# A change to a kernel

A Trainium2 kernel in raw Bass. Each change is traced through the code before it is run; then its result is given, and at the end why.

## The inputs

From the reference program:

~~~python
D_MODEL = 1024
BATCH = 1
SEQ = 1024
DEPTH = 1
DEC_BATCH = 8
DEC_SEQ = 1
PAST_LEN = 8192
PAGE_SIZE = 128
HEAD_DIM = 64
DSA_GROUPS = ((128, 1), (512, 4), (2048, 16))
DSA_HG = 4
DSA_NG = len(DSA_GROUPS)
DSA_HEADS = DSA_HG * DSA_NG
DSA_OUT = DSA_HG * HEAD_DIM
MLA_HEADS = 8
MLA_NOPE = 64
MLA_ROPE = 32
MLA_V = 64
MLA_Q_LORA = 384
MLA_KV_LORA = 256
MLA_ROW = MLA_KV_LORA + MLA_ROPE
MLA_OUT = MLA_HEADS * MLA_V
MLA_SCALE = (MLA_NOPE + MLA_ROPE) ** -0.5
ROPE_THETA = 10000.0
MEM_TOKENS = 256
MEM_HEADS = 4
MEM_HEAD_DIM = 64
MEM_WIDTH = MEM_HEADS * MEM_HEAD_DIM
D_FF = 4 * D_MODEL
REL_BUCKETS = 32
REL_MAX_DIST = 2048
EPS = 1e-6
Q_BLOCK = 128
IN_SIZES = (DSA_HEADS * HEAD_DIM,) * 3 + (MLA_Q_LORA, MLA_KV_LORA, MLA_ROPE, D_MODEL, D_MODEL)
IN_WIDTH = sum(IN_SIZES)
kernel_name = 'hybrid_dilated_mla_memory_decoder_step'
~~~

The reference program's inputs, by name, type and shape:

~~~text
x_prompt: float32 [1, 1024, 1024]
x_sample: float32 [8, 1, 1024]
mem_prompt: float32 [1, 256, 1024]
cache_dsa_w128: float32 [1, 8, 128, 2, 4, 64]
cache_dsa_w512: float32 [1, 8, 512, 2, 4, 64]
cache_dsa_w2048: float32 [1, 8, 2048, 2, 4, 64]
cache_mla: float32 [1, 640, 128, 288]
cache_mem_kv: float32 [1, 8, 256, 2, 4, 64]
page_table: int32 [8, 64]
rel_bias: float32 [32, 12]
g_mix: float32 [1, 1024]
w_in: float32 [1, 1024, 5024]
g_q: float32 [1, 384]
w_uq: float32 [1, 384, 768]
g_kv: float32 [1, 256]
w_uk: float32 [1, 256, 8, 64]
w_uv: float32 [1, 256, 8, 64]
w_pa: float32 [1, 256, 1024]
w_pb: float32 [1, 512, 1024]
w_o: float32 [1, 1024, 1024]
g_cross: float32 [1, 1024]
g_mem: float32 [1, 1024]
w_cq: float32 [1, 1024, 256]
w_ckv: float32 [1, 1024, 512]
w_co: float32 [1, 256, 1024]
g_mlp: float32 [1, 1024]
w_up: float32 [1, 1024, 4096]
w_down: float32 [1, 4096, 1024]
g_final: float32 [1024]
~~~

## The kernel

This version passes the check below. Parts that the changes do not touch are left out, as marked.

~~~python
from contextlib import ExitStack
import numpy as np
import concourse.bass as bass
from concourse import mybir
F32 = mybir.dt.float32
F32R = mybir.dt.float32r
I32 = mybir.dt.int32
ALU = mybir.AluOpType
ACT = mybir.ActivationFunctionType
AX_X = mybir.AxisListType.X
AX_XY = mybir.AxisListType.XY
P = 128
D = 1024
KD = D // P
SEQ = 1024
NB = 8
T = SEQ + NB
NT = 3
TC = T // NT
QT = SEQ // P
# ... lines 21 to 24 left out
NG = 3
HG = 4
HD = 64
TAPS = 128
GW = HG * HD
DSA_W = NG * GW
VROW = 3 * P - 1
# ... lines 32 to 34 left out
H = 8
# ... lines 36 to 38 left out
MLA_SCALE = (NOPE + ROPE) ** -0.5
# ... lines 40 to 49 left out
CG = 3
# ... lines 51 to 55 left out
MT = MEM // P
# ... lines 57 to 61 left out
QKV_CH = OFF_CQ // P
LAT_CH = (QL + KL) // P
C_ID, C_SWAP, C_CAUSAL, C_HM, C_E = 0, P, 2 * P, 3 * P, 3 * P + 8
C_FLIP = C_E + 8
C_W = C_FLIP + P
def sub(a, *dims):
    return bass.AP(tensor=a.tensor, offset=a.offset, ap=[list(a.ap[0])] + [list(d) for d in dims])
# ... lines 69 to 84 left out
        self.eng, self.sem, self.n = eng, sem, 0
# ... lines 86 to 111 left out
def stage_dsa(nc, ins, outs, dsa, upper, top, sem, sb, ps, mats, ones, qkvT, oaT, obT, rel_scr, rec_scr, s_out,
# ... lines 113 to 115 left out
    ident = mats[:, C_ID:C_ID + P]
# ... lines 117 to 126 left out
    HB = NB // 2
# ... lines 128 to 136 left out
        def _(pe):
            for c in range(QKV_CH):
                last = nc.tensor.transpose(ps[0:NB, 2 + c // 4, (c % 4) * P:(c % 4 + 1) * P],
                                           qkvT[:, c, SEQ:T], ident)
            last.then_inc(s_turned, 1)
        @block.gpsimd
        def _(pool):
            nc.gpsimd.memset(q_two[:].bitcast(F32), 0.0).then_inc(s_parts, 1)
            nc.gpsimd.tensor_tensor(pick_b[:], mats[0:LO + NB, C_ID:C_ID + NB], mats[0:LO + NB, C_ID + LO:C_ID + LO + NB],
                                    ALU.add).then_inc(s_parts, 1)
        @block.vector
        def _(dve):
            dve.wait_ge(s_turned, 1)
            flat = ps[0:NB, 2:7, :].rearrange("p b n -> p (b n)")
            nc.vector.tensor_copy(skv[:].rearrange("p a n -> p (a n)"), flat[:, 0:3 * DSA_W]).then_inc(s_copied, 1)
            dve.wait_ge(s_parts, 2)
            nc.vector.tensor_copy(q_two[0:NB, :], flat[:, 0:DSA_W]).then_inc(s_parts, 1)
            dve.wait_ge(s_parts, 3)
            nc.vector.tensor_tensor(q_two[LO:LO + NB, :], flat[:, 0:DSA_W], q_two[0:NB, :].bitcast(F32), ALU.subtract)
        @block.sync
        def _(sp):
            for f in range(2):
                load_taps(sp, f, 0)
            sp.wait_ge(s_copied, 1)
            for g, (w, _d) in enumerate(GROUPS):
                for which in range(2):
                    sp.dma_start(outs[f"s_dsa_w{w}"][0, :, w - 1, which].rearrange("b h d -> b (h d)"),
                                 skv[:, 1 + which, g * GW:(g + 1) * GW]).then_inc(s_kept, 16)
    with ExitStack() as st:
        NK = 4
        ROWS = NB * HG
# ... lines 168 to 171 left out
        stat = sb(st, "s_stat", [ROWS, 4])
# ... lines 173 to 187 left out
            def _(sp):
                for b in range(NB):
                    a = rel_scr[0:1, P - 1:P]
                    src = bass.AP(tensor=a.tensor, offset=a.offset, ap=[[VROW, HG], [HG * VROW, NG], [1, TAPS + 1]])
                    sp.dma_start(sbias[b * HG:(b + 1) * HG], src).then_inc(bias_in, 16)
                for f in range(2):
                    sp.wait_ge(k_used, (f + 1) * HB)
                    load_taps(sp, f, 1)
                sp.wait_ge(s_kept, 16 * 2 * NG)
            @block.gpsimd
            def _(pool):
                nc.gpsimd.memset(pd[:], 0.0).then_inc(cleared, 1)
# ... lines 200 to 250 left out
            def _(act):
                act.wait_ge(maxed, 1)
                nc.scalar.activation(sfull[:].rearrange("p g n -> p (g n)"), sfull[:].rearrange("p g n -> p (g n)"),
                                     ACT.Exp, bias=stat[:, 1:2], accum_out=stat[:, 2:3]).then_inc(s_exp, 1)
# ... lines 255 to 318 left out
        return bass.AP(tensor=a.tensor, offset=a.offset, ap=[[1, P], [VROW, HG], [1, n]])
    with ExitStack() as st:
        kst = sb(st, "kst", [P, 2, GW])
        turned, copied, k_copied = sem("kv_turned"), sem("kv_copied"), sem("k_copied_out")
# ... lines 323 to 326 left out
        def rows_of(g, i, which):
            w, d = GROUPS[g]
            buf = outs[f"p_dsa_w{w}"][0, 0][:, which].rearrange("r h d -> r (h d)")
            if g == 0:
                return buf
            if g == 1:
                return buf.rearrange("(n r) f -> r n f", r=d)[i // 2]
            return buf.rearrange("(n r) f -> r n f", r=d // 2)[i]
# ... lines 335 to 359 left out
            def _(act):
                for u in range(NUN):
                    act.wait_ge(turned, u + 1)
                    nc.scalar.activation(vtok[:, u, :], ps[:, u % 2, 256:512], ACT.Copy).then_inc(copied, 1)
                for g in range(2):
                    act.wait_ge(flipped, 2 * g + 2)
                    nc.scalar.activation(tab01[:, g].rearrange("p h n -> p (h n)"),
                                         ps[:, 2 + 2 * g:4 + 2 * g, :].rearrange("p a n -> p (a n)"), ACT.Copy)
                act.wait_ge(flipped, 5)
                nc.scalar.activation(tab2[:].rearrange("p h n -> p (h n)"), ps[:, 6, :], ACT.Copy)
            @block.vector
            def _(dve):
                for n, u in enumerate(kunits):
                    dve.wait_ge(turned, u + 1)
                    if n >= 2:
                        dve.wait_ge(k_stored[n % 2], n // 2 * 16)
                    nc.vector.tensor_copy(kst[:, n % 2, :], ps[:, 6 + n % 2, 0:GW]).then_inc(k_copied, 1)
# ... lines 377 to 399 left out
        maxed, probs, turned = sem("dsa_maxed"), sem("dsa_probs"), sem("dsa_turned")
        pt_a, pt_v, summed, moved = sem("dsa_pt_a"), sem("dsa_pt_v"), sem("dsa_summed"), sem("dsa_moved")
        with nc.Block() as block:
            @block.sync
            def _(sp):
                for u, (g, i, q, _prev, d) in enumerate(units):
                    sp.wait_ge(probs, u + 1)
                    if g == 0:
                        dst = rec_scr[i * P:(i + 1) * P, g, :]
                    elif g == 1:
                        dst = rec_scr[:, g, :].rearrange("(n r) f -> r n f", r=d)[i // 2, (i % 2) * P:(i % 2 + 1) * P]
                    else:
                        dst = rec_scr[:, g, :].rearrange("(n r) f -> r n f", r=d // 2)[i]
                    sp.dma_start(dst, rec[:, u, :]).then_inc(rec_out, 16)
# ... lines 414 to 523 left out
def stage_mla(nc, ins, outs, top, sem, sb, ps, mats, ones, gq, gkv, latT, lat, obT, part_scr, s_copy, end_phase,
              s_out, n_out,
              ident_n, eps, oaT, rec_scr, merge, qkvT, dsa, upper, row_of, sub_row):
    ident = mats[:, C_ID:C_ID + P]
# ... lines 528 to 532 left out
    BH = NB * H
# ... lines 534 to 549 left out
    sq = take([P, 3, T])
# ... lines 551 to 569 left out
    squared, added, sums, rooted, inverted = (sem("lat_squared"), sem("lat_added"), sem("lat_sums"), sem("lat_rooted"),
                                              sem("lat_inverted"))
# ... lines 572 to 574 left out
    made, drained = sem("slot_made"), sem("slot_drained")
# ... lines 576 to 587 left out
    with nc.Block() as block, nc.allow_non_contiguous_dma(reason="weights as they lie"):
# ... lines 589 to 613 left out
            def token_sums(a, squares):
                for i, lo in enumerate(tiles9):
                    last = nc.tensor.matmul(ps[:, 7 - a, i:i + 1], squares[:, lo:lo + P], ones[:, 0:1],
                                            start=True, stop=True, skip_group_check=True)
                last.then_inc(sums, 1)
# ... lines 619 to 739 left out
        def _(pool):
            nc.gpsimd.memset(qs[:], 0.0).then_inc(qs_zeroed, 1)
            n = 0
            for r, (f, g) in enumerate(rounds):
                if g:
                    pool.wait_ge(scaled, r + 1)
                    if n:
                        pool.wait_ge(w_added, n)
                    o = oaT[:, :, f * HC:(f + 1) * HC]
                    nc.gpsimd.tensor_tensor(o, o, o_of[g][:, :, f * HC:(f + 1) * HC], ALU.add).then_inc(w_added, 1)
                    n += 1
# ... lines 751 to 841 left out
        stat = sb(st, "mla_stat", [P, 4, 4])
# ... lines 843 to 845 left out
        inverted = sem("mla_inverted")
        turned = [sem("mla_turned_lo"), sem("mla_turned_hi")]
# ... lines 848 to 856 left out
            def _(sp):
                for j in range(UNIT):
                    t = ins["page_table"][0:1, j * UPB:j * UPB + 1]
                    sp.dma_start(row_of[j * SUB:(j + 1) * SUB, :].rearrange("s (b v) -> s b v", b=NB),
                                 bass.AP(tensor=t.tensor, offset=t.offset, ap=[[0, SUB], [NPAGES, NB], [1, UPB]])
                                 ).then_inc(tab_in, 16)
                for g, (w, _d) in enumerate(GROUPS):
                    src, dst = ins[f"cache_dsa_w{w}"][0], outs[f"s_dsa_w{w}"][0]
                    for b in range(NB):
                        sp.dma_start(dst[b, 0:w - 1].rearrange("r k h d -> (r k h d)"),
                                     src[b, 1:w].rearrange("r k h d -> (r k h d)")).then_inc(s_copy, 16)
# ... lines 868 to 1056 left out
    with ExitStack() as st:
# ... lines 1058 to 1068 left out
        turned, used = ([sem(f"smla_{x}{k}") for k in range(CG)] for x in ("rt_turned", "rt_used"))
# ... lines 1070 to 1083 left out
        with nc.Block() as block:
# ... lines 1085 to 1101 left out
            def _(pool):
                for u in range(1, NU):
                    if u >= UPB:
                        pool.wait_ge(valued, u - (UPB - 1))
                    pool.indirect_dma_start(
                        rows[u % UPB][:].rearrange("p n f -> p (n f)"), None, cache_rows,
                        bass.IndirectOffsetOnAxis(ap=row_of[:, u:u + 1], axis=0)).then_inc(landed[u % UPB], 16)
            @block.tensor
            def _(pe):
# ... lines 1111 to 1147 left out
                def unit(u, v):
                    first = isinstance(u, int) and u == 0
# ... lines 1150 to 1163 left out
            def _(act):
# ... lines 1165 to 1168 left out
                def exp(u):
# ... lines 1170 to 1172 left out
                    nc.scalar.activation(pr[half[s]].rearrange("p n i t -> p i n t"),
                                         ps[half[s], 0:4, 0:JN * SQ].rearrange("p i (n t) -> p i n t", n=JN), ACT.Exp,
                                         bias=negm[half[s], s:s + 1], scale=MLA_SCALE,
# ... lines 1176 to 1197 left out
            def _(dve):
                def turn(u, k):
                    v, n = u % UPB, CB // CG
                    if k == 0:
                        rows_in(dve, u // UPB, v)
                    at_least(dve, used[k], u)
                    nc.vector.transpose(rt[:, k * n:(k + 1) * n],
                                        rows[v][:, :, k * n * SQ:(k + 1) * n * SQ].rearrange("p n (c f) -> p c n f", c=n)
                                        ).then_inc(turned[k], 1)
# ... lines 1207 to 1225 left out
    with ExitStack() as st:
# ... lines 1227 to 1232 left out
        stat = sb(st, "mm_stat", [BH, 4])
# ... lines 1234 to 1240 left out
        shifted, weighed, done, turned = sem("mm_shifted"), sem("mm_weighed"), sem("mm_done"), sem("mm_turned")
        copied, unlat = sem("mm_copied"), sem("mm_unlat")
        with nc.Block() as block:
            @block.tensor
            def _(pe):
# ... lines 1246 to 1248 left out
                nc.tensor.transpose(ps[0:BH, 0, KL:ROW], qsc[0:ROPE, 2, :], ident_n(ROPE)).then_inc(q_turned, 1)
# ... lines 1250 to 1258 left out
                last.then_inc(turned, 1)
                pe.wait_ge(copied, 1)
# ... lines 1261 to 1266 left out
            def _(act):
                act.wait_ge(shifted, 1)
                nc.scalar.activation(w[:], m[:], ACT.Exp, bias=stat[:, 1:2], scale=MLA_SCALE).then_inc(weighed, 1)
            @block.vector
            def _(dve):
# ... lines 1272 to 1288 left out
                link(nc.vector.tensor_reduce(stat[:, 0:1], m[:], AX_X, ALU.max))
                nc.vector.tensor_scalar(stat[:, 1:2], stat[:, 0:1], -MLA_SCALE, None, ALU.mult).then_inc(shifted, 1)
# ... lines 1291 to 1293 left out
                link(nc.vector.tensor_reduce(stat[:, 2:3], wl[:], AX_X, ALU.add))
                link(nc.vector.reciprocal(stat[:, 3:4], stat[:, 2:3]))
                link(nc.vector.tensor_scalar(wn[:], w[:], stat[:, 3:4], None, ALU.mult))
                nc.vector.tensor_tensor(diag[:], sub(mats[0:BH, C_ID:C_ID + 1], [0, PARTS + 1 - HALF], [1, BH]),
# ... lines 1298 to 1305 left out
                dve.wait_ge(turned, 1)
                nc.vector.tensor_copy(olS[:], ps[:, 1:3, 0:BH]).then_inc(copied, 1)
                dve.wait_ge(unlat, 1)
                for odd in range(2):
                    nc.vector.tensor_copy(obT[VD * odd:VD * odd + VD, :, SEQ:T],
# ... lines 1311 to 1317 stand in the diff
    h_in = sem("h_in")
    def banks(s):
        return ps[:, 3 * s:3 * s + 3, 0:TC]
    def pieces(a):
        return a.rearrange("p (a t) -> p a t", a=NT)
    with ExitStack() as mg:
        mT = sb(mg, "mergedT", [P, KD, T])
        xnl = sb(mg, "gates_xn_lo", [P, KD, T], F32R)
        raw = sb(mg, "gate_w", [P, 2, KD, P])
        w_o = ins["w_o"][0].rearrange("(k p) n -> p k n", p=P)
        wo_landed = [sem("wo_landed0"), sem("wo_landed1")]
        with ExitStack() as st:
# ... lines 1330 to 1334 left out
            rstd = sb(st, "gates_rstd", [P, T])
# ... lines 1336 to 1341 left out
            w_in = ins["w_in"][0].rearrange("(k p) n -> p k n", p=P)
            w_pa = ins["w_pa"][0].rearrange("(k p) n -> p k n", p=P)
            w_pb = ins["w_pb"][0].rearrange("(k p) n -> p k n", p=P)
            with nc.Block() as block:
                @block.sync
                def _(sp):
                    def step(i):
                        for j, (off, w, kc) in enumerate(((OFF_GA, w_pa, 2), (OFF_GB, w_pb, 4))):
# ... lines 1350 to 1353 left out
                            sp.dma_start(raw[:, j], w_in[:, :, at(i * P + off, P)]).then_inc(landed[j], 16)
                    step(0)
                    sp.dma_start(rstd[:], rstd_scr).then_inc(rstd_in, 16)
                    with sp.Fori(1, KD) as i:
                        step(i)
                    for j in range(2):
                        sp.wait_ge(lo_made[j], KD)
                        sp.dma_start(raw[:, j], w_o[:, :, j * P:(j + 1) * P]).then_inc(wo_landed[j], 16)
                    sp.wait_ge(h_in, 16)
                @block.gpsimd
                def _(pool):
                    for k in range(KD):
                        pool.dma_start(xnl[:, k, :], xnl_scr[:, k, :]).then_inc(xnl_in[k], 16)
                    pool.dma_start(hT[:], x_scr).then_inc(h_in, 16)
                    pool.wait_ge(h_in, 16)
                @block.tensor
                def _(pe):
# ... lines 1371 to 1378 left out
                    def branch_product(i, j):
                        at_least(pe, w_in_p[j], i * 16 + 16)
                        at_least(pe, prod_read, i * 2 + j)
                        src, kc = (oaT, 2) if j == 0 else (obT, 4)
# ... lines 1383 to 1448 left out
        with ExitStack() as st:
# ... lines 1450 to 1455 left out
            summed = sem("h_summed")
            ssum, sq = oaT[:, 0], obT[:, 0:2]
            with nc.Block() as block:
                @block.sync
                def _(sp):
                    for c in range(2, KD):
                        s = c % 2
                        sp.wait_ge(lo_made[s], c // 2)
                        sp.dma_start(raw[:, s], w_o[:, :, c * P:(c + 1) * P]).then_inc(landed[s], 16)
# ... lines 1465 to 1503 left out
                    def add_square(c):
                        dve.wait_ge(squared, c + 1)
                        if c >= 2:
                            dve.wait_ge(summed, c - 1)
                        nc.vector.tensor_tensor(ssum, ssum, sq[:, c % 2], ALU.add).then_inc(summed, 1)
# ... lines 1509 to 1532 left out
    with ExitStack() as ca:
        rstd = oaT[:, 1]
# ... lines 1535 to 1558 left out
                def _(sp):
                    w_cq = ins["w_cq"][0].rearrange("(k p) n -> p k n", p=P)
                    sp.dma_start(wcq[:, :, 0:P], w_cq[:, :, 0:P]).then_inc(wcq_in[0], 16)
                    sp.dma_start(mem[:], ins["mem_prompt"][0].rearrange("(t p) d -> p t d", p=P)).then_inc(mem_in, 16)
                    sp.dma_start(wcq[:, :, P:GW], w_cq[:, :, P:GW]).then_inc(wcq_in[1], 16)
                    sp.dma_start(wkv[:], ins["w_ckv"][0].rearrange("(k p) n -> p k n", p=P)).then_inc(w_in, 16)
                    sp.wait_ge(kv_copied, MT)
                    sp.dma_start(outs["p_mem_kv"][0, 0].rearrange("(t p) a h d -> p t (a h d)", p=P), mkv[:]).then_inc(s_out, 16)
                    n_out[0] += 1
# ... lines 1568 to 1664 left out
        with ExitStack() as st:
            ROWS = NB * HG
            LO = 32
            HB = NB // 2
# ... lines 1669 to 1702 left out
            with nc.Block() as block:
                @block.sync
                def _(sp):
                    sp.dma_start(wco[:], ins["w_co"][0].rearrange("(k p) n -> p k n", p=P)).then_inc(wco_in, 16)
                    for b in range(NB):
                        sp.dma_start(kvt[:, b], ins["cache_mem_kv"][0, b].rearrange("(t p) a h d -> p t (a h d)", p=P)).then_inc(kv_in[b], 16)
                @block.gpsimd
                def _(pool):
                    nc.gpsimd.memset(q_two[:].bitcast(F32), 0.0).then_inc(s_set, 1)
                    nc.gpsimd.tensor_tensor(pick_b[:], mats[0:LO + NB, C_ID:C_ID + NB], mats[0:LO + NB, C_ID + LO:C_ID + LO + NB],
                                            ALU.add).then_inc(s_set, 1)
                    nc.gpsimd.memset(ptk[:], 0.0).then_inc(s_set, 1)
# ... lines 1715 to 1725 left out
                    def turn(u):
                        pe.wait_ge(normed, u + 1)
                        if u >= 1:
                            pe.wait_ge(pt_a, u)
                            pe.wait_ge(pt_v, u)
                        for h in range(HG):
                            for k in range(MT):
                                last = nc.tensor.transpose(ps[:, 4 + h // 2, ((h % 2) * MT + k) * P:((h % 2) * MT + k + 1) * P],
                                                           pr[:, u % 2, h, k * P:(k + 1) * P], ident)
                        last.then_inc(turned, 1)
# ... lines 1736 to 1812 left out
                def _(act):
# ... lines 1814 to 1824 left out
                    for u in range(QT + 1):
# ... lines 1826 to 1843 left out
                        if u == 7:
                            act.wait_ge(vs_turned, 1)
                            for h in range(HG):
                                out, src = sample_out(oh, h)
# ... lines 1848 to 1855 left out
                def _(dve):
                    link = Link(dve, own)
                    def front(u):
                        dve.wait_ge(scored, u + 1)
                        src = ps[:, 2 * (u % 2):2 * (u % 2) + 2, :].rearrange("p a (b n) -> p b a n", b=2)
# ... lines 1861 to 1882 left out
                    def add_square(c):
                        dve.wait_ge(squared, c + 1)
                        if c >= 2:
                            dve.wait_ge(h_summed, c - 1)
                        nc.vector.tensor_tensor(ssum, ssum, sq[:, c % 2], ALU.add).then_inc(h_summed, 1)
# ... lines 1888 to 1895 left out
                    for u in range(QT + 1):
# ... lines 1897 to 1905 left out
                        if u < QT:
                            dve.wait_ge(turned, u + 1)
                            if u >= 2:
                                dve.wait_ge(summed, u - 1)
# ... lines 1910 to 1916 left out
                        if u == NB // 2 - 1:
                            dve.wait_ge(s_scored_b, NB)
                            nc.vector.tensor_copy(s_stat[:, 3:4], ones[0:ROWS, 0:1]).then_inc(s_scored, 1)
# ... lines 1920 to 1937 left out
                    for h in range(HG):
                        out, src = sample_out(ol, h)
                        last = nc.vector.tensor_tensor(out, src, sample_out(oh, h)[0].bitcast(F32), ALU.subtract)
                    last.then_inc(oc_lo, 1)
                    for c in range(KD):
                        dve.wait_ge(made[c % 2], c // 2 + 1)
                        h = pieces(hT[:, c, :])
                        nc.vector.tensor_tensor(h, h, banks(c % 2), ALU.add).then_inc(added[c % 2], 1)
                        if c >= 2:
                            add_square(c - 1)
# ... lines 1948 to 1954 stand in the diff
        wh = sb(st, "mlp_w_hi", [P, 2, KD, P], F32R)
        wl = sb(st, "mlp_w_lo", [P, 2, KD, P], F32R)
        raw = oaT.rearrange("p c t -> p (c t)")[:, 0:2 * D].rearrange("p (s k n) -> p s k n", s=2, k=KD)
        sq = obT[:, 0:2, :]
        landed, hi_made, lo_made, made, drained = (
            [sem(f"mlp_{x}{s}") for s in range(2)] for x in ("landed", "w_hi", "w_lo", "made", "bank_read"))
        x_upper, x_lower, spread, rooted, inverted = (sem("mlp_x_hi"), sem("mlp_x_lo"), sem("mlp_spread"),
                                                sem("mlp_rooted"), sem("mlp_inverted"))
        h_squared, h_summed = sem("mlp_h_squared"), sem("mlp_h_summed")
        squared, u_hi, u_lo = sem("u_squared"), sem("mlp_u_hi"), sem("mlp_u_lo")
# ... lines 1965 to 1970 stand in the diff
                def step(i):
                    for j in range(2 * KD):
                        s = j % 2
                        at_least(sp, lo_made[s], i * KD + j // 2)
                        if j < KD:
                            src = w_up[:, :, at(i * D + j * P, P)]
                        else:
# ... lines 1978 to 1983 stand in the diff
                    for j in range(2 * KD):
                        s = j % 2
                        x_hi, x_lo = (xnh, xnl) if j < KD else (uh, ul)
                        at_least(pe, lo_made[s], i * KD + (j // 2 + 1))
                        at_least(pe, drained[s], i * KD + j // 2)
# ... lines 1989 to 1996 left out
                        last.then_inc(made[s], 1)
                for t in range(NT):
                    if t == 2:
                        pe.wait_ge(rooted, 1)
# ... lines 2001 to 2006 stand in the diff
                    for k in range(lo, hi):
                        nc.scalar.activation(xnh[:, k], hT[:, k], ACT.Copy, scale=gains[:, 2, k:k + 1]).then_inc(x_upper, 1)
                def square(c):
                    act.wait_ge(drained[c % 2], NP * KD - KD // 2 + c // 2 + 1)
                    if c == 0:
                        act.wait_ge(spread, NT)
                    if c >= 3:
                        act.wait_ge(h_summed, c - 2)
                    nc.scalar.activation(ssum if c == 0 else sq[:, c % 2], hT[:, c], ACT.Square).then_inc(h_squared, 1)
                def step(i, last=False):
                    for j in range(2 * KD):
# ... lines 2018 to 2020 left out
                        nc.scalar.activation(wh[:, s], raw[:, s], ACT.Copy).then_inc(hi_made[s], 1)
# ... lines 2022 to 2025 left out
                        if 1 <= j <= KD:
                            at_least(act, squared, i * KD + j)
                            nc.scalar.activation(uh[:, j - 1], sq[:, 1 - s], ACT.Copy).then_inc(u_hi, 1)
                for t in range(NT):
                    act.wait_ge(spread, t + 1)
                    nc.scalar.activation(rstd[:, t * TC:(t + 1) * TC], ps[:, 6 + t % 2, 0:TC], ACT.Sqrt,
                                         bias=eps[:, 0:1], scale=1.0 / D).then_inc(rooted, 1)
                upper_x(0, 2)
                step(0)
                with act.Fori(1, NP - 1) as i:
# ... lines 2036 to 2041 stand in the diff
                    s = j % 2
                    at_least(dve, hi_made[s], i * KD + (j // 2 + 1))
                    at_least(dve, made[s], i * KD + j // 2)
                    nc.vector.tensor_tensor(wl[:, s], raw[:, s], wh[:, s].bitcast(F32), ALU.subtract).then_inc(lo_made[s], 1)
                def hidden(i, j):
# ... lines 2047 to 2052 left out
                    nc.vector.tensor_tensor(pieces(sq[:, s]), banks(s), pieces(rstd), ALU.mult).then_inc(drained[s], 1)
                    at_least(dve, drained[s], i * KD + (j // 2 + 1))
                    nc.vector.scalar_tensor_tensor(out=sq[:, s], in0=sq[:, s], scalar=0.0, in1=sq[:, s],
# ... lines 2056 to 2058 left out
                    nc.vector.tensor_tensor(ul[:, j], sq[:, s], uh[:, j].bitcast(F32), ALU.subtract).then_inc(u_lo, 1)
                def residual(i, j):
                    s = j % 2
                    at_least(dve, made[s], i * KD + (j // 2 + 1))
                    h = pieces(hT[:, j - KD])
                    nc.vector.tensor_tensor(h, h, banks(s), ALU.add).then_inc(drained[s], 1)
                def last_residual(m):
                    dve.wait_ge(made[1], m)
                    h = pieces(hT[:, KD - 1])
                    nc.vector.tensor_tensor(h, h, banks(1), ALU.add).then_inc(drained[1], 1)
                def lower_x(lo, hi):
                    for k in range(lo, hi):
                        dve.wait_ge(x_upper, k + 1)
                        nc.vector.scalar_tensor_tensor(out=xnl[:, k], in0=hT[:, k], scalar=gains[:, 2, k:k + 1],
                                                       in1=xnh[:, k].bitcast(F32), op0=ALU.mult,
                                                       op1=ALU.subtract).then_inc(x_lower, 1)
                def add_square(c):
                    dve.wait_ge(h_squared, c + 1)
                    if c >= 2:
                        dve.wait_ge(h_summed, c - 1)
                    nc.vector.tensor_tensor(ssum, ssum, sq[:, c % 2], ALU.add).then_inc(h_summed, 1)
                def step(i, last=False):
                    for j in range(2 * KD):
# ... lines 2082 to 2084 left out
                        if isinstance(i, int) and i == 0 and j == 1:
                            for t in range(NT):
                                dve.wait_ge(rooted, t + 1)
                                nc.vector.reciprocal(rstd[:, t * TC:(t + 1) * TC], rstd[:, t * TC:(t + 1) * TC]
                                                     ).then_inc(inverted, 1)
                            dve.wait_ge(inverted, NT)
# ... lines 2091 to 2093 left out
                            last_residual(i * KD)
                        if last and j >= KD + 3:
                            add_square(j - 2 - KD)
                lower_x(0, 2)
                step(0)
# ... lines 2099 to 2163 stand in the diff
        phase_sems = []
        def sem(name):
            phase_sems.append(nc.alloc_semaphore(name=name))
            return phase_sems[-1]
        def end_phase():
# ... lines 2169 to 2171 left out
        def sb(stack, name, shape, dt=F32):
            return stack.enter_context(nc.sbuf_tensor(name, shape, dt))
        def dram(name, shape):
            return nc.dram_tensor(name, shape, F32, kind="Internal").ap()
        ps = top.enter_context(nc.psum_tensor("ps", [P, 8, 512], F32))
        mats = sb(top, "mats", [P, C_W])
        ones = sb(top, "ones", [P, P])
        gains = sb(top, "gains", [P, 5, KD])
        gq = sb(top, "gq", [P, 3])
        gkv = sb(top, "gkv", [P, 2])
        eps = sb(top, "eps", [P, 1])
        xnh = sb(top, "xn_hi", [P, KD, T], F32R)
        ident = mats[:, C_ID:C_ID + P]
        x_scr = dram("x_scr", [P, KD, T])
        xnl_scr = dram("xnl_scr", [P, KD, T])
        rstd_scr = dram("rstd_scr", [P, T])
# ... lines 2188 to 2190 left out
        s_copy = top.enter_context(nc.semaphore("s_copy"))
        s_out = top.enter_context(nc.semaphore("s_out"))
        n_out = [0]
        def ident_n(n):
            return mats[0:n, C_ID:C_ID + n]
        def product3(out, w_hi, w_lo, x_hi, x_lo, k, last_k):
            for w, x, first, stop in ((w_hi, x_hi, k == 0, False), (w_hi, x_lo, False, False),
                                      (w_lo, x_hi, False, k == last_k)):
                for t in range(NT):
                    last = nc.tensor.matmul(out[:, t, 0:TC], w, x[:, k, t * TC:(t + 1) * TC], start=first, stop=stop)
            return last
        def norm_stage(name, src, dst, gain, chunks, lo=0, hi=T, pieces=NT, loads=None):
            width = (hi - lo) // pieces
            squared, summed, spread, rooted = (sem(f"{name}_{x}") for x in
                                               ("squared", "summed", "spread", "rooted"))
            own = sem(f"{name}_own")
            with ExitStack() as st:
                ssum = sb(st, f"{name}_ssum", [P, pieces, width])
                root = sb(st, f"{name}_root", [P, pieces, width])
                rstd = sb(st, f"{name}_rstd", [P, pieces, width])
                cols = [slice(lo + t * width, lo + (t + 1) * width) for t in range(pieces)]
                with nc.Block() as block:
                    if loads:
                        @block.sync
                        def _(sp):
                            loads(sp)
                    @block.scalar
                    def _(act):
                        for t in range(pieces):
                            nc.scalar.activation(dst[:, 0:chunks, cols[t]], src[:, 0:chunks, cols[t]],
                                                 ACT.Square).then_inc(squared, 1)
                        for t in range(pieces):
                            act.wait_ge(spread, t + 1)
                            nc.scalar.activation(root[:, t, :], ps[:, t, 0:width], ACT.Sqrt,
                                                 bias=eps[:, 0:1],
                                                 scale=1.0 / (chunks * P)).then_inc(rooted, 1)
                    @block.tensor
                    def _(pe):
                        for t in range(pieces):
                            pe.wait_ge(summed, t + 1)
                            nc.tensor.matmul(ps[:, t, 0:width], ones[:], ssum[:, t, :],
                                             start=True, stop=True).then_inc(spread, 1)
# ... lines 2233 to 2249 left out
        oaT = sb(top, "oaT", [P, 2, T])
        obT = sb(top, "obT", [P, 4, T])
# ... lines 2252 to 2256 left out
        xnl = sb(inp, "xn_lo", [P, KD, T], F32R)
        hT, squares = qkvT[:, QKV_CH - KD:QKV_CH], qkvT[:, 0:QT + 1, 0:D]
        rstd = oaT[:, 0, :]
        XS = 4
        xt = latT.rearrange("p c t -> p (c t)")[:, 0:XS * D].rearrange("p (s d) -> p s d", s=XS)
        with ExitStack() as st:
# ... lines 2263 to 2267 left out
            squared, rooted, inverted, spread = (sem("x_squared"), sem("x_rooted"), sem("x_inverted"),
# ... lines 2269 to 2273 left out
            with nc.Block() as block, nc.allow_non_contiguous_dma(reason="gains are short columns"):
                @block.sync
                def _(sp):
                    sp.dma_start(mats[:], ins["const_mats"]).then_inc(mats_in, 16)
                    for t in range(QT + 1):
                        n = P if t < QT else NB
                        src = ins["x_prompt"][0, t * P:(t + 1) * P, :] if t < QT else ins["x_sample"][:, 0, :]
                        if t >= XS:
                            sp.wait_ge(x_turned, t - XS + 1)
                            sp.wait_ge(squared, t - XS + 1)
                        sp.dma_start(xt[0:n, t % XS, :], src).then_inc(x_in[t % XS], 16)
                @block.scalar
                def _(act):
# ... lines 2287 to 2306 left out
                    nc.scalar.activation(rtok[:, 1], rtok[:, 0], ACT.Sqrt, bias=eps[:, 0:1],
                                         scale=1.0 / D).then_inc(rooted, 1)
# ... lines 2309 to 2357 left out
        with inp:
            raw = obT.rearrange("p c t -> p (c t)")[:, 0:2 * D].rearrange("p (s k n) -> p s k n", s=2, k=KD)
            wh = sb(inp, "win_hi", [P, 2, KD, P], F32R)
            wl = sb(inp, "win_lo", [P, 2, KD, P], F32R)
            landed, hi_made, lo_made, used, drained = (
# ... lines 2363 to 2370 left out
            def out_of(c):
                dst = qkvT[:, c, :] if c < QKV_CH else latT[:, c - QKV_CH, :]
                return dst.rearrange("p (a t) -> p a t", a=NT)
            with nc.Block() as block, nc.allow_non_contiguous_dma(reason="narrow rope columns"):
# ... lines 2375 to 2414 left out
                def _(act):
                    def upper(s, i, extra=0):
                        act.wait_ge(landed[s], i * 16 + 16 + extra)
                        at_least(act, used[s], i)
                        nc.scalar.activation(wh[:, s], raw[:, s], ACT.Copy).then_inc(hi_made[s], 1)
                    def upper_x(lo, hi):
                        for k in range(lo, hi):
                            nc.scalar.activation(xnh[:, k], hT[:, k], ACT.Copy, scale=gains[:, 0, k:k + 1]).then_inc(x_hi, 1)
# ... lines 2423 to 2432 left out
                def _(dve):
                    def lower(s, i):
                        dve.wait_ge(hi_made[s], i + 1)
                        at_least(dve, used[s], i)
                        nc.vector.tensor_tensor(wl[:, s], raw[:, s], wh[:, s].bitcast(F32),
                                                ALU.subtract).then_inc(lo_made[s], 1)
                    def lower_x(lo, hi):
                        for k in range(lo, hi):
                            dve.wait_ge(x_hi, k + 1)
                            nc.vector.scalar_tensor_tensor(out=xnl[:, k], in0=hT[:, k], scalar=gains[:, 0, k:k + 1],
                                                           in1=xnh[:, k].bitcast(F32), op0=ALU.mult,
                                                           op1=ALU.subtract).then_inc(x_lo, 1)
                    def drain(s, i, dst):
                        dve.wait_ge(used[s], i + 1)
                        nc.vector.tensor_tensor(dst, psv(s), rstd_pieces, ALU.mult).then_inc(drained[s], 1)
# ... lines 2448 to 2455 left out
                    with dve.Fori(1, HALF) as i:
                        lower(0, i)
                        dve.wait_ge(used[1], i)
                        nc.vector.tensor_tensor(qkv_chunk(i * 2 - 1), psv(1), rstd_pieces, ALU.mult).then_inc(drained[1], 1)
# ... lines 2460 to 2463 left out
                        drain(1, c // 2 - 1, out_of(c - 1))
                        lower(1, c // 2)
                        drain(0, c // 2, out_of(c))
                    drain(1, N_CH // 2 - 1, out_of(N_CH - 1))
        merge = stage_dsa(nc, ins, outs, dsa, upper, top, sem, sb, ps, mats, ones, qkvT, oaT, obT, rel_scr, rec_scr, s_out,
# ... lines 2469 to 2481 stand in the diff
        'w_pb', 'w_o', 'g_cross', 'g_mem', 'w_cq', 'w_ckv', 'w_co', 'g_mlp', 'w_up', 'w_down', 'g_final']
_OUTS = [('y_prompt', (1, SEQ, D)), ('y_sample', (NB, 1, D)),
         ('p_dsa_w128', (1, 1, 128, 2, HG, HD)), ('p_dsa_w512', (1, 1, 512, 2, HG, HD)),
         ('p_dsa_w2048', (1, 1, SEQ, 2, HG, HD)), ('p_mla_rows', (1, 1, SEQ, ROW)),
         ('p_mem_kv', (1, 1, MEM, 2, HG, HD)),
         ('s_dsa_w128', (1, NB, 128, 2, HG, HD)), ('s_dsa_w512', (1, NB, 512, 2, HG, HD)),
         ('s_dsa_w2048', (1, NB, 2048, 2, HG, HD)), ('s_mla_rows', (1, NB, 1, ROW))]
def constants():
    f = np.float32
    mats = np.zeros((P, C_W), f)
    mats[:, C_ID:C_ID + P] = np.eye(P)
    for p in range(P):
        mats[p, C_SWAP + (p ^ (ROPE // 2))] = 1
    q, k = np.arange(P)[:, None], np.arange(P)[None, :]
    mats[:, C_CAUSAL:C_CAUSAL + P] = np.where(k <= q, 0, -BIG)
    mats[:, C_FLIP:C_FLIP + P] = np.eye(P)[::-1]
    for c in range(2):
        for h in range(HG):
            mats[:, C_HM + c * HG + h] = (2 * c + np.arange(P) // HD) == h
    for b in range(NB):
        mats[0:NB * HG, C_E + b] = np.arange(NB * HG) // HG == b
    onehot = np.zeros((REL_BUCKETS + 1, NTAB, VROW), f)
    for g, (group, d) in enumerate(TABLES):
# ... lines 2505 to 2524 left out
def kernel(**inputs):
# ... lines 2526 to 2528 left out
    arrays, ins, outs = {}, {}, {}
    for name, a in [(n, inputs[n]) for n in _INS] + list(constants().items()):
        a = np.ascontiguousarray(a)
        arrays[f"in_{name}"] = a
        ins[name] = nc.dram_tensor(f"in_{name}", a.shape, mybir.dt.from_np(a.dtype), kind="ExternalInput").ap()
    for name, shape in _OUTS:
        outs[name] = nc.dram_tensor(f"out_{name}", shape, F32, kind="ExternalOutput").ap()
# ... lines 2536 to 2538 left out
~~~

## The check

Each version is built for the chip and then run in the instruction-level simulator with its race detector on. The run must end, and the outputs must be finite and agree with the reference within bounds. A version can fail by a data race, a semaphore race, a deadlock, NaN or inf, wrong values, a read of memory that it has not written, or a refusal by the build. The simulator fills memory that was never written with NaN and refuses most reads of bytes that still belong to an earlier tile.

## Change 1, to the kernel above

~~~diff
--- before.py
+++ after.py
@@ -1311,7 +1311,7 @@
                                           sub(ps[0:VD, 3, odd * NB:odd * NB + 1], [2 * NB, H // 2], [1, NB]))
     dsa.close()
     lat.close()
-def stage_rest(nc, ins, outs, top, sem, sb, ps, mats, ones, eps, gains, oaT, obT, x_scr, xnl_scr, rstd_scr, s_out, n_out, ident_n,
+def stage_rest(nc, ins, outs, top, sem, sb, ps, mats, ones, eps, gains, oaT, obT, x_scr, xnl_scr, rstd_scr, s_copy, s_out, n_out, ident_n,
                norm_stage, end_phase, xnh, product3):
     ident = mats[:, C_ID:C_ID + P]
     hT = sb(top, "hT", [P, KD, T])
@@ -1948,7 +1948,10 @@
                     add_square(KD - 1)
     end_phase()
     with ExitStack() as st:
-        xnl = sb(st, "mlp_xn_lo", [P, KD, T], F32R)
+        with ExitStack() as up:
+            xnl = sb(up, "mlp_xn_lo", [P, KD, T], F32R)
+        y_all = sb(st, "y", [P, KD, T])
+        y = y_all[:].rearrange("p c t -> p (c t)")[:, 0:QT * D].rearrange("p (s d) -> p s d", s=QT)
         ssum, rstd = obT[:, 2], obT[:, 3]
         uh = sb(st, "u_hi", [P, KD, T], F32R)
         ul = sb(st, "u_lo", [P, KD, T], F32R)
@@ -1965,6 +1968,17 @@
         w_up = ins["w_up"][0].rearrange("(k p) n -> p k n", p=P)
         w_down = ins["w_down"][0].rearrange("(k p) n -> p k n", p=P)
         NP = FF // D
+        y_s = raw[0:NB, 0].rearrange("p k n -> p (k n)")
+        gb = rstd[:, 0:D]
+        f_stat = sb(st, "final_stat", [P, 2, QT + 1])
+        Y_BANK = (6, 0, 4)
+        STAT_COLS = ((P, slice(0, QT // 2)), (P, slice(QT // 2, QT)), (NB, slice(QT, QT + 1)))
+        g_in, f_summed, f_rooted, f_inverted = sem("g_final_in"), sem("f_summed"), sem("f_rooted"), sem("f_inverted")
+        y_turned, y_copied, y_out = sem("y_turned"), sem("y_copied"), sem("y_out")
+        def sum_bank(t):
+            return 2 if t < QT // 2 else 3
+        def rows_of(t):
+            return P if t < QT else NB
         with nc.Block() as block:
             @block.sync
             def _(sp):
@@ -1978,6 +1992,16 @@
                             src = w_down[:, at(i * KD, KD), (j - KD) * P:(j - KD + 1) * P]
                         sp.dma_start(raw[:, s], src).then_inc(landed[s], 16)
                 steps(sp, NP, step)
+                g = ins["g_final"][0:1]
+                sp.wait_ge(drained[1], (NP - 1) * KD + KD // 2)
+                sp.dma_start(gb, bass.AP(tensor=g.tensor, offset=g.offset, ap=[[0, P], [1, D]])).then_inc(g_in, 16)
+                for t in range(QT + 1):
+                    sp.wait_ge(y_copied, t + 1)
+                    dst = outs["y_prompt"][0, t * P:(t + 1) * P, :] if t < QT else outs["y_sample"][:, 0, :]
+                    sp.dma_start(dst, y[:, t] if t < QT else y_s).then_inc(y_out, 16)
+                sp.wait_ge(s_copy, 16 * NG * NB)
+                sp.wait_ge(s_out, 16 * n_out[0])
+                sp.wait_ge(y_out, 16 * (QT + 1))
             @block.tensor
             def _(pe):
                 def step(i):
@@ -2001,6 +2025,31 @@
                     nc.tensor.matmul(ps[:, 6 + t % 2, 0:TC], ones[:], ssum[:, t * TC:(t + 1) * TC],
                                      start=True, stop=True).then_inc(spread, 1)
                 steps(pe, NP, step)
+                def turn(t, lo, hi):
+                    n = rows_of(t)
+                    for c in range(lo, hi):
+                        last = nc.tensor.transpose(ps[0:n, Y_BANK[t % 3] + c // 4, (c % 4) * P:(c % 4 + 1) * P],
+                                                   hT[:, c, t * P:t * P + n], ident)
+                    if hi == KD:
+                        last.then_inc(y_turned, 1)
+                pe.wait_ge(drained[0], NP * KD)
+                pe.wait_ge(drained[1], NP * KD - 1)
+                turn(0, 0, KD - 1)
+                turn(1, 0, KD - 1)
+                pe.wait_ge(drained[1], NP * KD)
+                turn(0, KD - 1, KD)
+                turn(1, KD - 1, KD)
+                turn(2, 0, KD)
+                pe.wait_ge(h_summed, KD - 1)
+                for t in range(QT + 1):
+                    n = rows_of(t)
+                    last = nc.tensor.matmul(ps[0:n, sum_bank(t), t:t + 1], ssum[:, t * P:t * P + n], ones[:, 0:1],
+                                            start=True, stop=True)
+                    if t in (QT // 2 - 1, QT):
+                        last.then_inc(f_summed, 1)
+                for t in range(3, QT + 1):
+                    pe.wait_ge(y_copied, t - 2)
+                    turn(t, 0, KD)
             @block.scalar
             def _(act):
                 def upper_x(lo, hi):
@@ -2036,6 +2085,10 @@
                     step(i)
                 step(NP - 1, True)
                 square(KD - 1)
+                for m, (n, cols) in enumerate(STAT_COLS):
+                    act.wait_ge(f_summed, min(m, 1) + 1)
+                    nc.scalar.activation(f_stat[0:n, 0, cols], ps[0:n, sum_bank(cols.start), cols], ACT.Sqrt, bias=eps[0:n, 0:1],
+                                         scale=1.0 / D).then_inc(f_rooted, 1)
             @block.vector
             def _(dve):
                 def split(i, j):
@@ -2099,65 +2152,24 @@
                 with dve.Fori(1, NP - 1) as i:
                     step(i)
                 step(NP - 1, True)
+                add_square(KD - 2)
                 last_residual(NP * KD)
-                add_square(KD - 2)
                 add_square(KD - 1)
-    with ExitStack() as st:
-        y = sb(st, "y", [P, 2, D])
-        gb = sb(st, "g_final_rows", [P, D])
-        stat = sb(st, "final_stat", [P, 2, QT + 1])
-        g_in, summed, rooted, inverted = sem("g_final_in"), sem("f_summed"), sem("f_rooted"), sem("f_inverted")
-        turned, copied = sem("y_turned"), sem("y_copied")
-        y_out = [sem("y_out0"), sem("y_out1")]
-        with nc.Block() as block:
-            @block.tensor
-            def _(pe):
-                for t in range(QT + 1):
-                    n = P if t < QT else NB
-                    last = nc.tensor.matmul(ps[0:n, 7, t:t + 1], ssum[:, t * P:t * P + n], ones[:, 0:1],
-                                            start=True, stop=True)
-                last.then_inc(summed, 1)
-                for t in range(QT + 1):
-                    n = P if t < QT else NB
-                    if t >= 2:
-                        pe.wait_ge(copied, t - 1)
-                    for c in range(KD):
-                        last = nc.tensor.transpose(ps[0:n, 2 * (t % 2) + c // 4, (c % 4) * P:(c % 4 + 1) * P],
-                                                   hT[:, c, t * P:t * P + n], ident)
-                    last.then_inc(turned, 1)
-            @block.scalar
-            def _(act):
-                act.wait_ge(summed, 1)
-                for n, cols in ((P, slice(0, QT)), (NB, slice(QT, QT + 1))):
-                    nc.scalar.activation(stat[0:n, 0, cols], ps[0:n, 7, cols], ACT.Sqrt, bias=eps[0:n, 0:1],
-                                         scale=1.0 / D).then_inc(rooted, 1)
-            @block.vector
-            def _(dve):
-                dve.wait_ge(rooted, 2)
-                for n, cols in ((P, slice(0, QT)), (NB, slice(QT, QT + 1))):
-                    nc.vector.reciprocal(stat[0:n, 1, cols], stat[0:n, 0, cols]).then_inc(inverted, 1)
-                dve.wait_ge(inverted, 2)
                 dve.wait_ge(g_in, 16)
                 for t in range(QT + 1):
-                    n = P if t < QT else NB
-                    dve.wait_ge(turned, t + 1)
-                    if t >= 2:
-                        dve.wait_ge(y_out[t % 2], 16 * (t // 2))
+                    n = rows_of(t)
+                    if t in (0, QT // 2, QT):
+                        m = t // (QT // 2)
+                        cols = STAT_COLS[m][1]
+                        dve.wait_ge(f_rooted, m + 1)
+                        nc.vector.reciprocal(f_stat[0:n, 1, cols], f_stat[0:n, 0, cols]).then_inc(f_inverted, 1)
+                        dve.wait_ge(f_inverted, m + 1)
+                    dve.wait_ge(y_turned, t + 1)
+                    lo = Y_BANK[t % 3]
+                    dst = y[:, t] if t < QT else y_s
                     nc.vector.scalar_tensor_tensor(
-                        out=y[0:n, t % 2, :].rearrange("p (a n) -> p a n", a=2),
-                        in0=ps[0:n, 2 * (t % 2):2 * (t % 2) + 2, :], scalar=stat[0:n, 1, t:t + 1],
-                        in1=gb[0:n].rearrange("p (a n) -> p a n", a=2), op0=ALU.mult, op1=ALU.mult).then_inc(copied, 1)
-            @block.sync
-            def _(sp):
-                g = ins["g_final"][0:1]
-                sp.dma_start(gb[:], bass.AP(tensor=g.tensor, offset=g.offset, ap=[[0, P], [1, D]])).then_inc(g_in, 16)
-                for t in range(QT + 1):
-                    n = P if t < QT else NB
-                    sp.wait_ge(copied, t + 1)
-                    dst = outs["y_prompt"][0, t * P:(t + 1) * P, :] if t < QT else outs["y_sample"][:, 0, :]
-                    sp.dma_start(dst, y[0:n, t % 2, :]).then_inc(y_out[t % 2], 16)
-                sp.wait_ge(y_out[0], 16 * (QT // 2 + 1))
-                sp.wait_ge(y_out[1], 16 * (QT // 2))
+                        out=dst.rearrange("p (a n) -> p a n", a=2), in0=ps[0:n, lo:lo + 2, :], scalar=f_stat[0:n, 1, t:t + 1],
+                        in1=gb[0:n].rearrange("p (a n) -> p a n", a=2), op0=ALU.mult, op1=ALU.mult).then_inc(y_copied, 1)
 def build(nc, ins, outs):
     top = ExitStack()
     with top:
@@ -2469,13 +2481,8 @@
                   n_out, ident_n)
         stage_mla(nc, ins, outs, top, sem, sb, ps, mats, ones, gq, gkv, latT, lat, obT, part_scr, s_copy, end_phase, s_out, n_out,
                   ident_n, eps, oaT, rec_scr, merge, qkvT, dsa, upper, row_of, sub_row)
-        stage_rest(nc, ins, outs, top, sem, sb, ps, mats, ones, eps, gains, oaT, obT, x_scr, xnl_scr, rstd_scr, s_out, n_out,
+        stage_rest(nc, ins, outs, top, sem, sb, ps, mats, ones, eps, gains, oaT, obT, x_scr, xnl_scr, rstd_scr, s_copy, s_out, n_out,
                    ident_n, norm_stage, end_phase, xnh, product3)
-        with nc.Block() as block:
-            @block.sync
-            def _(sp):
-                sp.wait_ge(s_copy, 16 * NG * NB)
-                sp.wait_ge(s_out, 16 * n_out[0])
         end_phase()
 _INS = ['x_prompt', 'x_sample', 'mem_prompt', 'cache_dsa_w128', 'cache_dsa_w512', 'cache_dsa_w2048', 'cache_mla',
         'cache_mem_kv', 'page_table', 'rel_bias', 'g_mix', 'w_in', 'g_q', 'w_uq', 'g_kv', 'w_uk', 'w_uv', 'w_pa',
~~~

### Trace

1. The diff, hunk by hunk.
 - `stage_rest` gains the argument `s_copy`.
 - `xnl` moves into an inner `ExitStack` that closes at once, and `y_all` `[P, KD, T]` follows it, with the view `y` `[P, 8, 1024]`.
 - New names: `y_s` (slot 0 of `raw`), `gb` (`rstd[:, 0:D]`), `f_stat`, `Y_BANK`, `STAT_COLS`, the `f_*` and `y_*` semaphores, `sum_bank`, `rows_of`.
 - SP: loads `gb` behind `drained[1]`, stores y, and takes over the waits on `s_copy` and `s_out`.
 - PE: `turn`, with the token sums in banks 2 and 3.
 - ACT: three Sqrt instructions.
 - DVE: `add_square(KD - 2)` moves ahead of `last_residual`; the final scaling joins the block. The old final block goes.
 - `build`: passes `s_copy`; the closing wait block goes.

2. Does `y` clobber `xnl`, whose stack is closed before use? Both are 8·1032·4 = 33024 bytes, so `y_all` takes the freed space. `xnl` is written by `lower_x` and read by PE in the up products. The first `y` write on DVE follows `dve.wait_ge(y_turned, 1)`, which comes from a transpose that PE issues after `steps(pe, NP, step)`. The Trainium skill's TensorE page says matmuls complete in program order, so every `xnl` read is over. Each name's bytes are written under that name before they are read: `xnl` by `lower_x`, `y[:, t]` by the scaling ahead of its store. No access to `xnl` comes later.

3. Space: five `[P,8,1032]` tensors (hT, xnh, xnl or y, uh, ul) make 165120 bytes; oaT and obT 24768; wh and wl 16384; mats 2112; ones 512; gains, gq, gkv and eps 184. That is 209080, and `f_stat` adds 2·9·4 = 72, giving 209152 of about 212,800. Padding is not counted and lines are left out, so no exact total is formed. The growth over the passing version is only 72 bytes plus padding.

4. Is `gb` loaded while `rstd` is still read? SP waits for `drained[1] >= (NP-1)*KD + KD//2` = 24+4 = 28. Slot 1 drains eight times per trip: hidden j=1,3,5,7, then residual c=1,3,5,7, with the c=7 one deferred into the next trip. In hidden, `at_least(dve, drained[s], i * KD + (j // 2 + 1))` for j=1 needs 8i+1 after its own increment, so the deferred residual must precede it. In the last trip the hidden drains are therefore 25, 26, 27, 28. `square(0)` agrees: it waits for `drained[0]` at 29. Value 28 is the j=7 multiply, the last read of `rstd`; j=6 is ahead of it on the strict-FIFO VectorE queue. The Sqrt and reciprocal on `rstd` are earlier still, through `rooted` and `inverted`. DVE reads `gb` only after `g_in` reaches 16.

5. Can the reordered `add_square(6)` deadlock before `last_residual`? In the last step, j = 11..15 calls `add_square(1..5)`. `add_square(6)` waits for `h_squared` 7 and `h_summed` 5. `square(6)` waits for `drained[0]` at 28+3+1 = 32, which is residual j=14, already issued, and `h_summed` 4. PE's product j=15 waits for `drained[1]` at 24+7 = 31, the c=5 residual. None of these needs the c=7 residual. ACT's exact placement of squares 0..6 is in left-out lines, but only `square(KD - 1)` stands after the step. `last_residual` then raises `drained[1]` to 32, `square(7)` runs, and `add_square(7)` brings `h_summed` to 7. No cycle shows.

6. First transposes. `drained[0] >= 32` covers c=0,2,4,6 and `drained[1] >= 31` covers c=1,3,5. `turn(0,0,7)` reads exactly chunks 0..6 into banks 6 and 7; `turn(1,0,7)` writes banks 0 and 1. `banks(0)` is 0..2, read for the last time by drain 32. Banks 6 and 7 last held the spread sums, read by ACT; `rooted`, then DVE's reciprocals, then `drained`, order those reads. Meanwhile `last_residual` reads banks 3..5 and writes `hT` chunk 7, both disjoint. Chunk 7 and `turn(2)` into banks 4 and 5 follow `drained[1] >= 32`.

7. Token sums: `pe.wait_ge(h_summed, KD - 1)` is 7, the final add into `ssum`. Columns 0..3 go to bank 2, columns 4..8 to bank 3; both have been drained. `f_summed` becomes 1 after t=3 and 2 after t=8. ACT m=0 reads bank 2 while PE may write bank 3, a different bank. m=1 and m=2 wait for 2, after which no matmul enters bank 3. Each sum is a one-matmul group, so a start clearing the bank's bits breaks no accumulation. `f_stat` is filled for columns 0..3, 4..7 on 128 rows and column 8 on 8 rows, exactly what the reciprocals read.

8. Turn rotation: t=3 waits for `y_copied >= 1` and reuses banks 6, 7 of t=0; t=5 waits for 3 and reuses t=2's banks 4, 5; t=8 waits for 6 and reuses t=5's. `y_turned` rises only when `hi == KD`, so it is 1, 2, 3 for the first three turns. PE never writes a pair that DVE is still reading.

9. DVE scaling: t=0, 4, 8 give m=0, 1, 2, waiting for `f_rooted` 1, 2, 3 and its own `f_inverted`, so the scalar is not read stale. Operands are one PSUM tensor and SBUF `gb`, all starting at partition 0, with shapes `[n,2,512]`; that is legal for VectorE. At t=8 `y_s` overwrites 1024 floats of `raw` slot 0: the ACT copy precedes DVE's split through `hi_made`, and that split is earlier on DVE with its completion tied to `lo_made` and the products. SP's last loads are long consumed.

10. Removed waits: the per-slot `y_out` waits guarded a two-slot y; now each t has its own place. SP ends with `y_out` at 16·9 = 144, `s_copy` at 16·3·8 = 384, and `s_out` at 16·`n_out[0]`, whose last printed addition is in the cross-memory phase. `end_phase` comes after the block. SP loads `gb` without waiting on any y result, so the `g_in` wait closes no cycle.

11. Weighing: no fault follows from the printed lines. The riskiest access is `y` over `xnl`, closed by `dve.wait_ge(y_turned, t + 1)` behind PE's final product; next is `gb` over `rstd`, closed by the count 28. The remaining doubt is an allocation used after its stack closes and the unseen ACT order. The forecast is a pass.

Verdict before the run: it passes the check (chance of passing: 82 in 100).

### Result

The version passed the check. It also gave the right result on a Trainium2 chip.

## Why change 1 passed

A near version failed with a data race:

~~~text
RaceCondition: Single-core race (core 0)
READ(mlp_xn_lo) without proper synchronization with prior op WRITE(u_hi) which is Activation instruction #622, but this READ is only synchronized with Activation instructions through #621.
Prior Instruction I-13243 : ACT Activation wait:S[u_squared]>=1 out=[dt.float32r@u_hi_set:[[8256, 128], [1, 1032]]] in=[dt.float32@obT_set:[[4128, 128], [1, 1032]], 0, 1, 0] func=ActivationFunctionType.Copy  update:S[mlp_u_hi]++1
[cut]
~~~

From that version to this one (the hunks that bear on the fault; 4 others are left out):

~~~diff
--- before.py
+++ after.py
@@ -1951,5 +1951,6 @@
         with ExitStack() as up:
             xnl = sb(up, "mlp_xn_lo", [P, KD, T], F32R)
-        y = sb(st, "y", [P, QT, D])
+        y_all = sb(st, "y", [P, KD, T])
+        y = y_all[:].rearrange("p c t -> p (c t)")[:, 0:QT * D].rearrange("p (s d) -> p s d", s=QT)
         ssum, rstd = obT[:, 2], obT[:, 3]
         uh = sb(st, "u_hi", [P, KD, T], F32R)
~~~

The fragile place is the early closing of `up`: `xnl` loses its reservation but is read in every up product.

Code: `xnl`, `[P, KD, T]`, takes 8·1032·4 = 33024 bytes per partition. The near version's `y`, `[P, QT, D]`, took 8·1024·4 = 32768. With allocations packed in order, `uh` therefore began 256 bytes (64 floats) before the end of `xnl`, over columns 968 to 1031 of chunk 7.

The message fits. It names `WRITE(u_hi)` against `READ(mlp_xn_lo)`, and the ACT instruction waiting for `u_squared` 1 is likely `uh[:, j - 1]` at j = 1, chunk 0. The reader is not named; likely it is the matmul on `x_lo`. Later trips read `xnl` again, so those columns would hold `uh` values: likely wrong on a chip too, not run.

`y_all = sb(st, "y", [P, KD, T])` covers all 33024 bytes, so `uh` starts at the end of `xnl`. Only `y` then shares those bytes, and its first write stands behind `dve.wait_ge(y_turned, t + 1)`, signalled by PE transposes issued after the last product. The skill's TensorE page has matmuls completing in program order, and a PE transpose is a matmul.

The deciding rule, that live tensors must not share bytes, follows from the code's sizes and the message.

The trace in hindsight. Step 2 decided it: "Both are 8·1032·4 = 33024 bytes" is the fact that keeps `uh` off `xnl`. The trace used it only for `y` over `xnl`, and did not say that a shorter `y` would let `uh` in; step 11 likewise named only `y` as a risk to the bytes of `xnl`.

The counts 28, 31, 32, 144 and 384 recompute. Step 5 rested on left-out lines for the order of squares and residuals, step 4 inferred the place of the deferred residual from a printed wait, and step 3 formed no full total. The pass settles in the simulator that the build fits and no deadlock or race arises on that order; the separate chip run gave the right result.

To carry over. When a tensor's stack is closed while the tensor is still in use so that another can take its bytes, compare the two sizes in bytes: a shorter replacement lets the next allocation overlap the tail.
